# A change to a kernel

A Trainium2 kernel in Tile. Each change is traced through the code before it is run; then its result is given, and at the end why.

## The inputs

From the reference program:

~~~python
D_MODEL = 2048
BATCH = 1
SEQ = 256
DEPTH = 1
HEAD_DIM = 128
N_HEADS = D_MODEL // HEAD_DIM
N_KV_HEADS = 4
ROPE_DIM = HEAD_DIM // 4
ROPE_THETA = 500000.0
N_IDX_HEADS = 16
IDX_DIM = 64
IDX_ROPE_DIM = IDX_DIM // 4
TOPK_MAX = 256
Q_BLOCK = 128
D_RNN = (4 * D_MODEL // 3) // 256 * 256
LRU_BLOCKS = 16
LRU_BLOCK = D_RNN // LRU_BLOCKS
CONV_WIDTH = 4
LRU_C = 8.0
D_FF = (8 * D_MODEL // 3 + 255) // 256 * 256
LN_EPS = 1e-5
DN_ALPHA = (2.0 * DEPTH) ** 0.25
DN_BETA = (8.0 * DEPTH) ** -0.25
IN_WIDTHS = (N_HEADS * HEAD_DIM, N_KV_HEADS * HEAD_DIM, N_KV_HEADS * HEAD_DIM,
             N_IDX_HEADS * IDX_DIM, IDX_DIM, N_IDX_HEADS, D_RNN, D_RNN, 2 * D_MODEL)
IN_TOTAL = sum(IN_WIDTHS)
kernel_name = "hybrid_dsa_rglru_macaron_deepnorm"
_drawn_inputs = setup_inputs
def setup_inputs(seed: int = 0) -> dict:
    key = jax.random.key(seed)
    ks = jax.random.split(key, 24)
    f32 = jnp.float32
    L = DEPTH
    def nrm(k, shape, fan_in, mult=1.0):
        return jax.random.normal(k, shape, f32) * (fan_in ** -0.5) * mult
    def gain(k):
        return 1.0 + 0.02 * jax.random.normal(k, (L, D_MODEL), f32)
    def bias(k, n):
        return 0.02 * jax.random.normal(k, (L, n), f32)
    u = jax.random.uniform(ks[13], (L, D_RNN), f32, minval=0.9, maxval=0.999)
    s = u ** (1.0 / LRU_C)
    lru_lambda = jnp.log(s) - jnp.log1p(-s)
    return {
        "x": jax.random.normal(ks[0], (BATCH, SEQ, D_MODEL), f32),
        "positions": jnp.tile(jnp.arange(SEQ, dtype=jnp.int32)[None, :], (BATCH, 1)),
        "ffn1_w_in": nrm(ks[1], (L, D_MODEL, 2 * D_FF), D_MODEL),
        "ffn1_w_out": nrm(ks[2], (L, D_FF, D_MODEL), D_FF, DN_BETA),
        "ln1_g": gain(ks[3]),
        "ln1_b": bias(ks[4], D_MODEL),
        "w_in": nrm(ks[5], (L, D_MODEL, IN_TOTAL), D_MODEL),
        "conv_w": nrm(ks[6], (L, CONV_WIDTH, D_RNN), CONV_WIDTH),
        "conv_b": bias(ks[7], D_RNN),
        "lru_wa": nrm(ks[8], (L, LRU_BLOCKS, LRU_BLOCK, LRU_BLOCK), LRU_BLOCK),
        "lru_ba": bias(ks[9], D_RNN),
        "lru_wx": nrm(ks[10], (L, LRU_BLOCKS, LRU_BLOCK, LRU_BLOCK), LRU_BLOCK),
        "lru_bx": bias(ks[11], D_RNN),
        "lru_lambda": lru_lambda,
        "w_attn_branch": nrm(ks[12], (L, N_HEADS * HEAD_DIM, D_MODEL), N_HEADS * HEAD_DIM),
        "w_rnn_branch": nrm(ks[14], (L, D_RNN, D_MODEL), D_RNN),
        "w_out": nrm(ks[15], (L, D_MODEL, D_MODEL), D_MODEL, DN_BETA),
        "ln2_g": gain(ks[16]),
        "ln2_b": bias(ks[17], D_MODEL),
        "ffn2_w_in": nrm(ks[18], (L, D_MODEL, 2 * D_FF), D_MODEL),
        "ffn2_w_out": nrm(ks[19], (L, D_FF, D_MODEL), D_FF, DN_BETA),
        "ln3_g": gain(ks[20]),
        "ln3_b": bias(ks[21], D_MODEL),
    }
def setup_inputs(seed=0):
    import zlib
    import numpy as np
    out = dict(_drawn_inputs(seed))
    spreads = {}
    factors = {'ln1_g': 2.724,
     'conv_b': 4.052,
     'lru_ba': 45.345,
     'lru_bx': 34.224,
     'ln2_g': 2.877,
     'ln2_b': 2.797,
     'ln3_g': 8.268,
     'ln3_b': 7.957}
    for name, (base, spread) in spreads.items():
        noise = np.random.default_rng([zlib.crc32(name.encode()), seed]).standard_normal(out[name].shape)
        drawn = base * np.exp(spread * noise) if base else spread * noise
        out[name] = __import__('jax').numpy.asarray(drawn.astype(out[name].dtype))
    for name, factor in factors.items():
        out[name] = (out[name] * factor).astype(out[name].dtype)
    return out
~~~

## The kernel

This version passes the check below. Parts that the changes do not touch are left out, as marked.

~~~python
from collections import deque
from contextlib import ExitStack
import concourse.bass as bass
import concourse.tile as tile
from concourse import mybir
from concourse._compat import with_exitstack
F32 = mybir.dt.float32
F32R = mybir.dt.float32r
I32 = mybir.dt.int32
AF = mybir.ActivationFunctionType
OP = mybir.AluOpType
AX = mybir.AxisListType.X
P = 128
S = 256
D = 2048
FF = 5632
NK = D // P
NKF = FF // P
NB = 4
NBK = NKF // NB
# ... lines 21 to 26 left out
ALPHA = 2.0 ** 0.25
# ... lines 28 to 40 left out
for _k, _w in (("ln1_g", NK), ("ln1_b", NK), ("ln2_g", NK), ("ln2_b", NK), ("ln3_g", 4), ("ln3_b", 4), ("conv_w", 4 * NR),
               ("conv_b", NR), ("ba", NR), ("bx", NR), ("lam", NR)):
    COLS[_k] = (_n, _w)
# ... lines 44 to 49 stand in the diff
K0_BUFS = 4
K1_BUFS = 3
# ... lines 52 to 57 left out
QUARTERS = {"P1": 0, "Q5": 1, "P6": 3, "P2": 2}
ORDER = (0, 1, 3, 2)
BEFORE = {"Q5": ("P1", 0, 1), "P6": ("Q5", 0, 3), "Q4": ("P2", 0, 2)}
# ... lines 61 to 88 stand in the diff
    forms = [(f, q) for q in chunks for f in FORMS]
    lead = len(plain) - len(forms) if lead is None else lead
    plan, plain = plain[:lead], plain[lead:]
    for f in forms:
        plan += [f] + plain[:1]
        plain = plain[1:]
    return plan
MIXED = {"wG": {nb: mixed_plan(NK, (0,)) for nb in WGA},
         "wab": {nb: mixed_plan(NH, (0,), 2) for nb in WAB},
# ... lines 98 to 106 stand in the diff
LAG_LN = 3
WARM = 10
WARM_END = 13
PIECE = 1024
class Weights:
    def __init__(self, nc, pool, pieces, on_piece):
        self.nc, self.pool, self.on_piece = nc, pool, on_piece
# ... lines 114 to 119 stand in the diff
        self.done = set()
        self.hl = {}
        self.loaded = 0
        self.split = 0
        self.cur = -1
        self.limit = None
        self.step = PIECE
# ... lines 127 to 133 stand in the diff
    def load_to(self, i):
        nc = self.nc
# ... lines 136 to 142 stand in the diff
                        t = self.fast_pool.tile([P, PIECE], F32, name=f"k{j}_{self.loaded}", tag=f"k{j}",
                                                bufs=(K0_BUFS, K1_BUFS)[j])
                    else:
                        t = self.pool.tile([P, PIECE], F32, name=f"raw{self.loaded}", tag="raw", bufs=RAW_BUFS)
                    nc.sync.dma_start(t, ap)
                    self.quarter[form[1], j] = t
            elif k not in self.raw:
                n = ap.shape[1]
                if form in QUADS.values():
                    t = [self.small(f"rq{self.loaded}_{j}") for j in range(4)]
                elif n == S:
                    t = self.pool.tile([P, 3 * P], F32, name=f"raw{self.loaded}", tag="at", bufs=2)
                else:
                    t = self.pool.tile([P, PIECE], F32, name=f"raw{self.loaded}", tag="raw", bufs=RAW_BUFS)
# ... lines 157 to 164 left out
                self.raw[k] = t
            self.loaded += 1
    def ahead(self, n=AHEAD):
        i = self.cur
        while n and i + 1 < len(self.pieces):
# ... lines 170 to 172 left out
    def add(self, q, i, j):
        v = self.quarter[q, i]
        self.nc.vector.tensor_tensor(v, v, self.quarter[q, j], op=OP.add)
# ... lines 176 to 182 stand in the diff
                    if (before, q) not in self.done:
                        return
                    self.done.remove((before, q))
                    self.add(q, a, b)
                    if f == "Q4":
# ... lines 188 to 193 stand in the diff
            t = self.quarter[q, 0]
        elif form == "Q3":
            t = self.quarter[q, 3]
        elif form == "P2":
            t = self.quarter[q, 2]
        else:
            t = self.quarter.pop((q, 1 if form == "P7" else 0))
        return t
    def small(self, name):
        return self.pool.tile([P, 512], F32, name=name, tag="u", bufs=U_BUFS)
    def quads(self, k, form):
        v = self.nc.vector
        b = self.raw[k]
        if form == QUADS["p1q3"]:
            t = self.sums[k] = [self.small(f"wq{self.split}_{j}") for j in range(2)]
# ... lines 209 to 220 left out
    def split_to(self, i, step=None):
        nc = self.nc
        step = step or self.step
        while self.split <= min(i, len(self.pieces) - 1):
            form = self.pieces[self.split][1]
            self.load_to(self.split)
# ... lines 227 to 233 stand in the diff
            if form in QUADS.values():
                parts = [(b, *(x[:, f * 512:(f + 1) * 512] for x in (h, l)))
                         for f, b in enumerate(self.quads(k, form))]
            elif form:
                src = self.wide(self.split, *form)
                parts = [(src, h, l)]
            else:
                parts = [tuple(x[:, q:min(n, q + step)] for x in (self.raw[k], h, l)) for q in range(0, n, step)]
            for src, hp, lp in parts:
# ... lines 243 to 249 stand in the diff
                    self.quarter.pop((q, 3))
                self.done.add(form)
            elif form in LASTS:
                del self.raw[k]
            self.split += 1
    def unit(self, n):
        if self.cur < 0 or self.off == self.size(self.cur):
            self.hl.pop(self.cur, None)
# ... lines 258 to 262 left out
            self.on_piece()
# ... lines 264 to 268 left out
class Background:
    def __init__(self):
        self.lanes = {}
    def add(self, lane, gen, width=1):
        self.lanes.setdefault(lane, [deque(), [], width])[0].append(gen)
    def step(self):
        for lane in list(self.lanes):
            queue, active, width = self.lanes[lane]
            for g in list(active):
                if next(g, StopIteration) is StopIteration:
                    active.remove(g)
            if len(active) < width and queue:
                g = queue.popleft()
                if next(g, StopIteration) is not StopIteration:
                    active.append(g)
    def busy(self, lane):
        return lane in self.lanes and bool(self.lanes[lane][0] or self.lanes[lane][1])
    def drain(self, *lanes):
        while any(self.busy(l) for l in lanes):
            self.step()
class Lazy:
    def __init__(self, n, per, make, ahead=1):
        self.n, self.per, self.make, self.ahead = n, per, make, ahead
        self.tiles = []
        self.made = 0
        self.halves = None
    def __len__(self):
        return self.n
    def __getitem__(self, k):
        while self.made < min(self.n // self.per, k // self.per + 1 + self.ahead):
            self.tiles += self.make(self.made)
            self.made += 1
        return self.tiles[k]
@with_exitstack
def tile_layer(ctx, tc, x_fm, x_tm, pos, f1a, f1o, wA, wki, wB, wG, lru, lru_x, wab, wrb, wo, f2a, f2o,
# ... lines 304 to 309 stand in the diff
    count = [0]
    def name(s):
        count[0] += 1
        return f"{s}{count[0]}"
    def U(s="u", dt=F32):
# ... lines 315 to 322 stand in the diff
        return pool.tile(shape, dt, name=s)
    def CB():
        return psum.tile([P, 512], F32, name=name("mm"), tag="mm", bufs=2)
    def OB():
        return psum.tile([P, 512], F32, name=name("ob"), tag="ob", bufs=2)
# ... lines 328 to 333 left out
        return [CB(), CB()] if turn[0] else [OB(), OB()]
    def BP():
# ... lines 336 to 348 stand in the diff
                s, nb, i = next(fills)
                k = NB * s + i
# ... lines 351 to 357 stand in the diff
        ap = {}
        for f, k in plan:
            if f == "c":
                pieces.append((w[:, k * 512:k * 512 + PIECE], None))
            else:
                if k not in ap:
                    ap[k] = w[:, k * 2048:(k + 1) * 2048]
                pieces.append((ap[k], QUADS[f]))
    def blocks(key, w, order):
        for nb in order:
            if nb in MIXED[key]:
                mixed(w[nb], MIXED[key][nb])
            else:
                plain([w[nb]])
    a_order = (6, 7, None, 4, 5, 0, 1, 2, 3)
    ffn_pieces(f1a, f1o, 1)
    for b in a_order:
        plain([wki if b is None else wA[b]])
# ... lines 376 to 378 left out
    for i in range(NR + LAG):
        if i < NR:
            plain([wB[RX + i], wB[RG + i]])
        if i == NR:
            plain([wG[4]])
        if i >= LAG:
            g, c = divmod(i - LAG, TPG)
            plain([lru[g][:, c * 2 * P:(c + 1) * 2 * P]])
    plain(wG[4 + nb] for nb in range(1, 4))
# ... lines 388 to 394 stand in the diff
    tri = C([P, P], "tri")
    G.memset(tri, 0.0)
# ... lines 397 to 400 left out
    def split_x(k2):
        r = []
        for c in range(2):
            src = xraw[k2][:, c * S:(c + 1) * S]
            hl = UHL("xs")
            A.activation(hl[:, 0], src, AF.Copy)
            V.tensor_tensor(hl[:, 1], src, hl[:, 0], op=OP.subtract)
            r.append(hl)
# ... lines 409 to 414 left out
    for _ in range(WARM):
        T.matmul(warm[:, :P], tri, tri, start=True, stop=True)
    cols = C([P, NCOLS], "cols")
# ... lines 418 to 421 left out
    G.iota(jp, pattern=[[1, P]], base=0, channel_multiplier=-1)
# ... lines 423 to 438 left out
        V.tensor_scalar(ident, jp, 0.0, None, op0=OP.is_equal)
# ... lines 440 to 446 left out
        V.tensor_tensor(tmp, tri, ident, op=OP.mult)
        V.tensor_reduce(own, tmp, axis=AX, op=OP.add)
        V.tensor_scalar(tri, tri, own, NEG, op0=OP.is_gt, op1=OP.mult)
# ... lines 450 to 485 left out
        V.tensor_tensor(ya, lam, n, op=OP.max)
        V.tensor_scalar(ya, ya, 86.0, None, op0=OP.min)
        V.tensor_scalar(n, ya, 1.4426950408889634, 12582912.0, op0=OP.mult, op1=OP.add)
        V.tensor_scalar(n, n, 12582912.0, None, op0=OP.subtract)
        yield
        r = SM(NR)
        V.scalar_tensor_tensor(r, n, 0.693359375, ya, op0=OP.mult, op1=OP.subtract)
# ... lines 493 to 503 left out
        V.tensor_tensor(e, e, bi.bitcast(F32), op=OP.mult)
        z = SM(NR)
        z2 = SM(NR)
        V.tensor_scalar(z, e, 2.0, None, op0=OP.add)
        V.reciprocal(z, z)
        V.tensor_tensor(z, z, e, op=OP.mult)
        V.tensor_tensor(z2, z, z, op=OP.mult)
# ... lines 511 to 516 left out
        V.tensor_tensor(q, q, z, op=OP.mult)
        V.scalar_tensor_tensor(q, q, 2.0, y, op0=OP.mult, op1=OP.add)
        V.tensor_scalar(sp2, q, LRU_C / 4, None, op0=OP.mult)
        V.tensor_scalar(sp4, q, -LRU_C / 2, None, op0=OP.mult)
    xs = Lazy(NK, 2, split_x, 0)
# ... lines 522 to 532 left out
    xs.ahead = 2
# ... lines 534 to 539 left out
    def left(src, forms, k, new=None):
# ... lines 541 to 549 left out
        V.tensor_tensor(l, s, h, op=OP.subtract)
        forms[k] = h, l
    def left_x(forms):
        for _ in range(7):
# ... lines 554 to 560 left out
    xf = {}
    bg.add("main", later(first_consts(), W.last.ins))
    bg.add("main", later(left_x(xf), W.last.ins))
    Y = [[None] * 4 for _ in range(2)]
    def load_x():
        for _ in range(9):
            yield
        for nb in range(4):
            for t in range(2):
                Y[t][nb] = U("y")
                nc.sync.dma_start(Y[t][nb], x_tm[t * P:(t + 1) * P, nb * 512:(nb + 1) * 512])
            ready.add(nb)
            yield
    bg.add("y", load_x())
    def row(v, nb, s):
        t = U(s)
# ... lines 577 to 583 stand in the diff
        for nb in range(4):
            gr, br = row(g, nb, "gr"), row(b, nb, "br")
            yield
            for t in range(2):
                y = Y[t][nb]
# ... lines 589 to 597 stand in the diff
        return v.rearrange("p (b c h) -> p b c h", h=2, c=4)
    def mmB(ps, x, w, first, last):
        T.matmul(ps, w[0], turns(x.rearrange("p a t -> p (a t)")), start=first, stop=False)
        T.matmul(ps[:, :S], w[1], turns(x[:, 0]), start=False, stop=last)
    def blockB(x):
        ps = MM()
        for k in range(len(x)):
            mmB(ps, x[k], W.unit(P), k == 0, k == len(x) - 1)
        return ps
    def three(ps, xh, xl, w, start, stop, seeded=False):
        h, l = (v.rearrange("p (a h c) -> p a c h", h=2, c=P) for v in w)
        T.matmul(ps, xh, h, start=start, stop=False, skip_group_check=seeded)
        T.matmul(ps, xh, l, start=False, stop=False, skip_group_check=seeded)
        T.matmul(ps, xl, h, start=False, stop=stop, skip_group_check=seeded)
    def tokens(ps, x, t, w, start, stop, seeded=False):
# ... lines 613 to 615 left out
        ln, x.halves = x.halves, None
        W.step = 512
        base = W.cur + 1
        W.limit = base + AHEAD
# ... lines 620 to 626 left out
        W.step = PIECE
# ... lines 628 to 631 left out
        W.limit = None
    def blockF(x, forms, plan, bank):
        c = e = None
        seen = set()
        last = {f: i for i, (f, k) in enumerate(plan)}
        top = max(last["c"], last.get("p2", 0)), max(last["c"], last.get("q4p6", 0))
        first = next(k for f, k in plan if f == "c")
        for i, (form, k) in enumerate(plan):
# ... lines 640 to 674 left out
    def sop(forms, q, i):
        return lambda r: tuple(v[:, i * P:(i + 1) * P] for v in forms[2 * q + r])
# ... lines 677 to 684 stand in the diff
        def banks(t):
            if not c[t]:
                c[t] = [(CB, OB)[t]() for _ in range(2)]
            return c[t]
        def first(k, end):
            ws = [W.unit(512) for _ in range(2)]
            for t in range(2):
                for j in range(2):
                    tokens(banks(t)[j], x[k], t, ws[j], k == 0, k == NK - 1)
            for t in range(2 if end else 0):
                s = U("z")
                urgent(A.activation, s, c[t][0], AF.Silu)
                urgent(V.tensor_tensor, s, s, c[t][1], op=OP.mult)
                done(0, t, s)
        def plain(n, k, end):
# ... lines 700 to 716 stand in the diff
                     "Q4": ("E", xop(x, k, 1, 1)), "Q5": ("D", sop(forms, k, 0)), "P6": ("A", sop(forms, k, 1)),
                     "P7": ("A", sop(forms, k, 2))}[form]
            ps = bank[n]
# ... lines 720 to 722 left out
            for r in range(2):
                three(ps[b], *op(r), W.unit(512), new and r == 0, end and r == 1, form not in ("P1", "Q5"))
            if not end:
                return
            if form == "P1":
                ps["A"] = CB()
                urgent(A.activation, ps["A"], ps["B"], AF.Copy, scale=-1.0)
            elif form == "Q5":
                z[n]["d"] = U("zd")
                urgent(A.activation, z[n]["d"], ps["D"], AF.Copy)
            elif form == "P6":
                z[n]["u"] = U("zu")
                urgent(A.activation, z[n]["u"], ps["A"], AF.Copy)
            elif form == "P7":
                ps["E"] = CB()
                urgent(A.activation, ps["E"], ps["A"], AF.Copy, scale=-1.0)
        skip = 0
# ... lines 740 to 746 stand in the diff
            if form == "o":
                fill()
            elif n == 0:
                first(k, end)
            elif form == "c":
# ... lines 752 to 757 stand in the diff
        p1, p6, p7, q5 = e[0][:, :S], e[0][:, S:], e[1][:, :S], e[1][:, S:]
        z, w, f = U("zm"), U("wm"), U("fm")
# ... lines 760 to 768 left out
        V.tensor_tensor(w, w, f, op=OP.add)
        return [[v[:, t * S:(t + 1) * S] for v in (z, w)] for t in range(2)]
    def column_block(x, forms, plan):
        if plan:
            return blockM(x, forms, plan)
# ... lines 774 to 777 left out
    def form_task(x, forms, k, new):
        f = U("f")
        for c in range(2):
            hl = x[2 * k + c]
            V.tensor_tensor(f[:, c * S:(c + 1) * S], hl[:, 0], hl[:, 1], op=OP.add)
        left(f, forms, k, new)
        yield
    def make_forms(x, new):
        forms = {}
# ... lines 787 to 789 left out
    def blockA(x, ps=None, finish=None, lag=0, ln=None, banks=None):
        seeded = ps is not None
        ps = ps or banks or pair()
# ... lines 793 to 803 left out
        for k0, k1 in ranges:
# ... lines 805 to 817 left out
    def sumB(ps, s=None):
# ... lines 819 to 826 left out
        return V.tensor_tensor(turns(dst), ordered(src), turns(sub), op=OP.subtract)
    def split(dst, f):
        A.activation(dst[:, 0], f, AF.Copy)
        V.tensor_tensor(dst[:, 1], f, dst[:, 0], op=OP.subtract)
    stats = {}
    def new_stats():
        stats["st"] = [pool.tile([P, 24], F32, name=name("st"), tag="st", bufs=2) for _ in range(2)]
    class Norm:
        last = False
        eps = 4.0 * EPS
        def chain(self, t):
# ... lines 838 to 841 left out
            V.tensor_scalar(ve, mv[:, 1:2], self.eps, None, op0=OP.add)
            G.tensor_tensor(r, ve, mhalf, op=OP.pow)
# ... lines 844 to 850 stand in the diff
            self.hs.halves = self
        def half(self, t):
            with tc.high_priority():
                self.emit(t)
        def emit(self, t):
            if t == 0:
                self.first = [UHL("hs") for _ in range(8)]
                self.f = [[U("f") for _ in range(2)] if self.forms is not None and nb in FAST else None
                          for nb in range(2)]
            for nb in range(2):
                self.norm(nb, t)
                ps = BP()
                for j in range(4):
                    T.transpose(ps[:, j * P:(j + 1) * P], Y[t][nb][:, j * P:(j + 1) * P], ident)
# ... lines 865 to 892 left out
        def block(self, nb):
# ... lines 894 to 896 left out
            hs = []
            for c2 in range(2):
                ps = BP()
                for c in range(2):
                    for t in range(2):
                        T.transpose(ps[:, c * S + t * P:c * S + (t + 1) * P],
                                    Y[t][nb][:, (2 * c2 + c) * P:(2 * c2 + c + 1) * P], ident)
                fast = self.forms is not None and nb in FAST
                fs = U("f") if fast else None
                for c in range(2):
                    hl = UHL("hs")
                    f = fs[:, c * S:(c + 1) * S] if fast else T1()
                    self.out(nb * 4 + c2 * 2 + c, hl, f, ps[:, c * S:(c + 1) * S])
                    hs.append(hl)
# ... lines 911 to 917 stand in the diff
        def __init__(self, g, b):
            self.g, self.b = g, b
        def product(self, x, sums):
            rows = [(row(self.g, nb, "gr"), row(self.b, nb, "br")) for nb in range(3)]
            ps = sums()
            with tc.manual_schedule():
                n = len(x)
                ws = []
                for k in range(n):
                    ws.append(W.unit(512))
# ... lines 928 to 931 left out
                self.turned(0)
                warm = BP()
                for _ in range(WARM_END):
# ... lines 935 to 955 left out
        def turned(self, t):
            ps = BP()
            for j in range(4):
                T.transpose(ps[:, j * P:(j + 1) * P], Y[t][3][:, j * P:(j + 1) * P], ident)
            o = U("o")
            for j in range(4):
                d, c = o[:, j * P:(j + 1) * P], ps[:, j * P:(j + 1) * P]
                A.activation(d, c, AF.Identity, scale=col("ln3_g", j), bias=col("ln3_b", j))
            nc.sync.dma_start(out[t, 3], o)
# ... lines 965 to 974 left out
    def columns(x, forms):
        n = len(x)
        turn[0] = 0
        for nb in range(3):
            banks = pair()
            if nb == 2:
                last = opened(pair())
            plan = MIXED["wo"].get(nb)
            if plan:
                ps = blockM(x, forms, plan, banks)
            else:
                for k in range(n):
                    w = W.unit(512)
# ... lines 988 to 991 left out
        return last
    def out_product(x, ln, ps):
        def end(t):
            with tc.high_priority():
                V.bn_stats(stats["st"][t][:, 18:24], ps[t])
                ln.chain(t)
# ... lines 998 to 1004 stand in the diff
                yield
            ps = BP()
            for k in range(NB):
                T.transpose(ps[:, k * P:(k + 1) * P], z[:, k * P:(k + 1) * P], ident)
            h, l = U("gh", F32R), U("gl", F32R)
            urgent(A.activation, h, ps, AF.Copy)
            urgent(V.tensor_tensor, l, ps, h, op=OP.subtract)
            g[n][t] = h, l
        def G(n, k):
            return lambda t: tuple(v[:, k * P:(k + 1) * P] for v in g[n][t])
        fills = deque(FILLS)
        open_ps = []
        def seed():
            s, nb, _ = fills[0]
            open_ps[:] = OB(), OB()
            assert nb in ready
            for t in range(2):
                A.activation(open_ps[t], Y[t][nb], AF.Copy, scale=2.0 if s else 2.0 * scale)
        def fill():
            if not open_ps:
                seed()
            s, nb, k0 = fills.popleft()
            for k in (k0, k0 + 1):
                w = W.unit(512)
                for t in range(2):
                    tokens(open_ps[t], G(s, k), t, w, False, k == NB - 1, True)
            if k0 + 2 == NB:
                for t in range(2):
                    A.activation(Y[t][nb], open_ps[t], AF.Copy, scale=0.5)
# ... lines 1034 to 1040 stand in the diff
        before = [G(NBK - 2, k) for k in range(NB)]
        def add(ps, x, first, stop):
            for k, v in enumerate(x):
                w = W.unit(512)
                for t in range(2):
                    tokens(ps[t], v, t, w, first and k == 0, stop and k == NB - 1)
        def sums():
            ps2 = [OB(), OB()]
            add(ps2, before, True, False)
            bg.drain("gate")
# ... lines 1051 to 1056 left out
            last = opened([CB(), CB()])
            add(ps2, final, False, True)
            summed(2, [[p] for p in ps2])
            return last
        if ln.last:
            ln.product(before + final, sums)
# ... lines 1063 to 1074 stand in the diff
        return mpool.tile([P, 512], dt, name=name(s), tag="ga", bufs=8)
    qT, kT, v, qiT = [None] * 8, [None] * 2, [None] * 2, [None] * 4
    kiT = C([P, S], "kiT")
    wi = C([P, 2, NIH], "wi")
    bias, score = (pool.tile([P, 3 * P], F32, name=n, tag="at", bufs=2) for n in ("bias", "score"))
# ... lines 1080 to 1088 left out
        V.tensor_tensor(a, t1, cb, op=OP.mult)
        V.tensor_tensor(b, t2, sb, op=OP.mult)
        V.tensor_tensor(d, t2, cb, op=OP.mult)
        V.tensor_tensor(e, t1, sb, op=OP.mult)
        V.tensor_tensor(t1, a, b, op=OP.subtract)
        V.tensor_tensor(t2, d, e, op=OP.add)
# ... lines 1095 to 1125 left out
        ps = BP()
# ... lines 1127 to 1137 left out
        ps = BP()
# ... lines 1139 to 1179 left out
        V.tensor_scalar(bt, sc, TAKEN, NEG, op0=OP.not_equal, op1=OP.mult)
# ... lines 1181 to 1183 left out
    done = set()
    pair_T, parts = {}, {}
    def head(h):
# ... lines 1187 to 1191 left out
        ps = BP()
# ... lines 1193 to 1210 left out
        ps = BP()
# ... lines 1212 to 1224 left out
        V.tensor_tensor(queries(pl), src, queries(ph), op=OP.subtract)
# ... lines 1226 to 1230 left out
        ps = BP()
# ... lines 1232 to 1257 left out
        ps = blockA(hs)
# ... lines 1259 to 1272 left out
    ga, forms = [], None
    for nb in range(4):
        if WGA and nb == WGA[0]:
            forms = make_forms(hs, QG)
        ps = column_block(hs, forms, MIXED["wG"].get(nb))
# ... lines 1278 to 1281 left out
    bg.drain("rope", "qk", "head")
    forms = make_forms(ya, QG) if WAB else None
    for nb in range(4):
        ps = column_block(ya, forms, MIXED["wab"].get(nb))
# ... lines 1286 to 1325 left out
        for gate in range(2):
# ... lines 1327 to 1333 left out
        for gate in range(2):
# ... lines 1335 to 1337 left out
        for gate in range(2):
            T.matmul(ps[:, gate * S:(gate + 1) * S], w[:, (2 + gate) * P:(3 + gate) * P], x, start=not gate, stop=False)
    def strips(ps, tiles, w):
        for gate in range(2):
# ... lines 1342 to 1345 left out
    def lru_gates(i, ps):
# ... lines 1347 to 1354 left out
        last = A.activation(vw[:, :S], r, AF.Tanh, scale=sp2[:, i:i + 1], bias=sp2[:, i:i + 1])
# ... lines 1356 to 1358 left out
    def gates(nb, banks=None):
        ps = blockA(hs, banks=banks)
# ... lines 1361 to 1363 left out
    xgs, xcs, tiles, lxs, pairs = {}, {}, [], [], []
    for j in range(NR + LAG):
# ... lines 1366 to 1391 left out
        if j >= LAG:
# ... lines 1393 to 1399 left out
            if c == TPG - 1:
# ... lines 1401 to 1404 left out
                last = lru_gates(k, ps)
# ... lines 1406 to 1408 left out
    for nb in range(1, 4):
        gates(nb)
    hs = None
    bg.drain("rec")
    mg = [None] * NK
    def merged(nb):
        for _ in range(4):
            yield
        for c2 in range(2):
# ... lines 1418 to 1422 left out
            for c in range(2):
                hl = (GA if c2 == 0 else QG if nb < 3 else U)("mg", F32R).rearrange("p (a t) -> p a t", a=2)
                split(hl, ps[:, c * S:(c + 1) * S])
                mg[4 * nb + 2 * c2 + c] = hl
            yield
    forms, mforms = make_forms(yr, U) if WRB else None, None
    for nb in range(4):
        if WO and nb == 3:
            mforms = make_forms(mg, U)
        ps = column_block(yr, forms, MIXED["wrb"].get(nb))
        for t in range(2):
            d = gr[nb][t]
            for o, p in matched(d, ps[t]):
                V.scalar_tensor_tensor(o, o, 1.0, p, op0=OP.add, op1=OP.mult)
# ... lines 1437 to 1458 stand in the diff
        return w
    def f_out(w):
        return c(w.reshape(NKF, P, 4, 2, P, 2).transpose(2, 1, 0, 3, 5, 4)).reshape(4, P, NKF * 512)
    def a_blocks(w):
        nk, n = w.shape[0] // P, w.shape[1] // 512
        return c(w.reshape(nk, P, n, 2, P, 2).transpose(2, 1, 0, 3, 5, 4)).reshape(n, P, nk * 512)
# ... lines 1465 to 1468 left out
    def quartered(key, w):
        for nb, plan in MIXED[key].items():
            for q in {k for f, k in plan if f in FORMS}:
                v = w[nb, :, q * 2048:(q + 1) * 2048]
                v[:] = c(v.reshape(P, 2, 4, 256).transpose(0, 2, 1, 3)).reshape(P, 2048)
        return w
# ... lines 1475 to 1477 left out
    xs = slots(x[0])
# ... lines 1479 to 1486 left out
    for g in range(GRP):
# ... lines 1488 to 1490 left out
        for m in (wa, wx):
# ... lines 1492 to 1494 left out
            d.append(diag.reshape(P, P))
        lr.append(np.stack(u, 1).reshape(P, -1))
        lx.append(np.concatenate([m[g, n, :P, P:] for m in (wa, wx) for n in range(4)] + d, axis=1))
    def pc(vec, n):
        return vec.reshape(n, P).T
    cols = np.concatenate([pc(ln1_g[0], NK), pc(ln1_b[0], NK), pc(ln2_g[0], NK), pc(ln2_b[0], NK), pc(ln3_g[0, 1536:], 4), pc(ln3_b[0, 1536:], 4)]
                          + [pc(regrouped(conv_w[0, k]), NR) for k in range(4)]
                          + [pc(regrouped(a[0]), NR) for a in (conv_b, lru_ba, lru_bx, lru_lambda)], axis=1)
# ... lines 1503 to 1513 stand in the diff
    import numpy as np
    import concourse.bacc as bacc
    from concourse.bass_utils import run_bass_kernel_spmd
    arrays = _layout(**{k: np.asarray(v) for k, v in inputs.items()})
    nc = bacc.Bacc("TRN2", target_bir_lowering=False, num_devices=1)
    args = [nc.dram_tensor(k, a.shape, mybir.dt.from_np(a.dtype), kind="ExternalInput").ap()
            for k, a in arrays.items()]
    args.append(nc.dram_tensor("out", (2, 4, P, 512), F32, kind="ExternalOutput").ap())
# ... lines 1522 to 1527 left out
    return y.reshape(S // 8, 2, 4, D).transpose(0, 2, 1, 3).reshape(1, S, D)
~~~

## The check

Each version is built for the chip and then run in the instruction-level simulator with its race detector on. The run must end, and the outputs must be finite and agree with the reference within bounds. A version can fail by a data race, a semaphore race, a deadlock, NaN or inf, wrong values, a read of memory that it has not written, or a refusal by the build. The simulator fills memory that was never written with NaN and refuses most reads of bytes that still belong to an earlier tile. Tile gives a tile its slot at its first write; tiles of one tag take their slots in the order in which the code first writes them, while other ready work may be reordered; a deadlock over slots is found when the kernel is built.

## Change 1, to the kernel above

~~~diff
--- before.py
+++ after.py
@@ -44,6 +44,7 @@
     _n += _w
 NCOLS = _n
 LAG = 2
+PRE_STEPS = 2
 U_BUFS = 49
 T_BUFS = 8
 RAW_BUFS = 6
@@ -61,28 +62,39 @@
 SUMS = 2
 PIECE = 1024
 FAST = (1, 2, 3)
+MADE = {1: (1,), **{n: (0, 3) for n in range(2, 8)}}
 WGA, WAB, WRB, WO = (), (0, 1, 2, 3,), (0, 1, 2, 3,), (0, 1, 2,)
 STEADY = ("o H P6 o Q3 P6 Q3 o P6 o Q3 P2 o P7 o P7 "
           "P7 P2 P2 c Q4 o Q4 h c Q4 h o h c h h c")
 EARLY = ("c c c c c c c c c c c c c c c c",
-         "P1 P1 Q5 Q5 P6 Q3 P6 Q3 o o P2 P7 o P7 o P2 c o c o c Q4 c Q4 c h c h c h c h h c")
+         "P1 P1 Q5 Q5 P6 Q3 P6 Q3 o o P2 P7 o P7 o P2 c o c o c Q4 c Q4 c h c h c h c h h c h h")
+FOUR = ("o H P6 o P6 Q3 P6 P6 o Q3 o P7 Q3 P7 o P7 Q3 P7 P2 o P2 Q4 h P2 o Q4 h h P2 o Q4 h h Q4 h h")
 LAST = "o H o P6 Q3 P6 Q3 o o P6 Q3 P2 P7 P7 P7 P2 P2 c Q4 Q4 c Q4 c c o o"
-def wide_plan():
+def chunks(layer, n):
+    if n == 0:
+        return ()
+    if n == 1:
+        return FAST[:2]
+    return (1, 0, 2, 3) if layer == 2 and len(MADE.get(n, ())) == 2 else FAST
+def wide_plan(layer):
     def fast(n):
-        return FAST[:2] if n == 1 else FAST
+        return chunks(layer, n) if n < NBK else ()
     def group(n, *items):
         return [(n, f, fast(n)[i]) for f, i in items if i < len(fast(n))]
     def head(n):
-        return group(n, ("P1", 0), ("Q5", 0), ("P1", 1), ("Q5", 1), ("P1", 2), ("Q5", 2)) if n < NBK else []
+        return group(n, *((f, i) for i in range(4) for f in ("P1", "Q5")))
+    def steps(n):
+        return LAST if n == NBK - 1 else EARLY[n] if n < 2 else FOUR if len(fast(n)) == 4 else STEADY
     plan = []
     for n in range(NBK):
         fill = [(n, "o", 0)]
-        h = head(n + 1)
-        plain = [(n, "c", k) for k in range(NK) if n == 0 or k // 4 not in fast(n)]
+        h = head(n + 1)[:-1]
+        plain = [(n, "c", k) for k in range(NK) if k // 4 not in fast(n)]
         left = {}
-        for f in (LAST if n == NBK - 1 else EARLY[n] if n < 2 else STEADY).split():
+        for f in steps(n).split():
             i = left[f] = left.get(f, -1) + 1
-            plan += fill if f == "o" else plain[i:i + 1] if f == "c" else h[i:i + 1] if f == "h" else head(n)[5:] if f == "H" else group(n, (f, i))
+            plan += (fill if f == "o" else plain[i:i + 1] if f == "c" else h[i:i + 1] if f == "h"
+                     else head(n)[-1:] if f == "H" else group(n, (f, i)))
     return plan
 def mixed_plan(n, chunks, lead=None):
     plain = [("c", k) for q in range(n // 4) if q not in chunks for k in (4 * q, 4 * q + 2)]
@@ -98,9 +110,13 @@
          "wrb": {nb: mixed_plan(NR, (0,)) for nb in WRB},
          "wo": {nb: mixed_plan(NK, (0,)) for nb in WO}}
 FILLS = [(n, nb, k) for n in range(NBK - 1) for nb in range(4 if n < NBK - 2 else 2) for k in (0, 2)]
-PLAN = wide_plan()
-assert sum(f == "o" for _, f, _ in PLAN) == len(FILLS), (sum(f == "o" for _, f, _ in PLAN), len(FILLS))
-assert len(set(PLAN)) == len(PLAN) - sum(f == "o" for _, f, _ in PLAN) + len({n for n, f, _ in PLAN if f == "o"})
+PLANS = {layer: wide_plan(layer) for layer in (1, 2)}
+for _layer, _plan in PLANS.items():
+    _own = [p for p in _plan if p[1] != "o"]
+    assert len(_plan) - len(_own) == len(FILLS)
+    assert len(set(_own)) == len(_own)
+    assert set(_own) == {(n, f, k) for n in range(NBK) for k in chunks(_layer, n) for f in ("P1", "P2", "Q3", "Q4", "Q5", "P6", "P7")} | {
+        (n, "c", k) for n in range(NBK) for k in range(NK) if k // 4 not in chunks(_layer, n)}
 FINAL = ((2, NKF - 2 * NB, NKF - NB), (0, NKF - NB, NKF), (1, NKF - NB, NKF), (2, NKF - NB, NKF),
          (3, NKF - 2 * NB, NKF))
 LAG_T, LAG_T0 = 2, 5
@@ -114,6 +130,8 @@
         self.fast_pool = None
         self.pieces = pieces
         self.raw = {}
+        self.made = {}
+        self.last_pool = False
         self.sums = {}
         self.quarter = {}
         self.added = 0
@@ -127,7 +145,9 @@
         self.off = 0
     def key(self, i):
         ap, form = self.pieces[i]
-        return id(ap) if form else i
+        return id(ap) if form and not isinstance(form, tuple) else i
+    def wide_form(self, form):
+        return isinstance(form, tuple) and form[1] not in self.made
     def size(self, i):
         ap, form = self.pieces[i]
         return ap.shape[1] if not form else 512 if form == QUADS["p2"] else PIECE
@@ -136,7 +156,7 @@
         while self.loaded <= min(i, len(self.pieces) - 1):
             ap, form = self.pieces[self.loaded]
             k = self.key(self.loaded)
-            if isinstance(form, tuple):
+            if self.wide_form(form):
                 if form[0] in QUARTERS:
                     j = QUARTERS[form[0]]
                     if j < 2:
@@ -176,7 +196,7 @@
     def sums_to(self, i):
         while self.added <= min(i, self.loaded - 1):
             form = self.pieces[self.added][1]
-            if isinstance(form, tuple):
+            if self.wide_form(form):
                 f, q = form
                 if f in BEFORE:
                     before, a, b = BEFORE[f]
@@ -188,6 +208,8 @@
                         self.quarter.pop((q, 2))
             self.added += 1
     def wide(self, i, form, q):
+        if q in self.made:
+            return self.raw.pop(i)
         self.sums_to(i)
         assert self.added > i
         if form in ("P1", "Q5", "P6"):
@@ -227,7 +249,7 @@
             k = self.key(self.split)
             n = self.size(self.split)
             if n == S:
-                h, l = (self.pool.tile([P, S], F32R, name=f"{c}{self.split}", tag="t", bufs=T_BUFS) for c in ("wh", "wl"))
+                h, l = (self.fast_pool.tile([P, S], F32R, name=f"{c}{self.split}", tag="t", bufs=T_BUFS) for c in ("wh", "wl"))
             else:
                 h = self.pool.tile([P, PIECE], F32R, name=f"wh{self.split}", tag="wh", bufs=HL_BUFS)
                 l = self.pool.tile([P, PIECE], F32R, name=f"wl{self.split}", tag="wl", bufs=HL_BUFS)
@@ -243,7 +265,7 @@
                 nc.scalar.activation(hp, src, AF.Copy)
                 self.last = nc.vector.tensor_tensor(lp, src, hp, op=OP.subtract)
             self.hl[self.split] = (h, l)
-            if isinstance(form, tuple):
+            if self.wide_form(form):
                 f, q = form
                 if f == "Q3":
                     self.add(q, 1, 3)
@@ -304,6 +326,7 @@
                cols_d, ln1_g, ln1_b, ln2_g, ln2_b, ln3_g, ln3_b, out):
     nc = tc.nc
     pool = ctx.enter_context(tc.tile_pool(name="sb", bufs=1))
+    dram = ctx.enter_context(tc.tile_pool(name="dr", bufs=1, space=bass.MemoryType.DRAM))
     psum = ctx.enter_context(tc.tile_pool(name="ps", bufs=1, space=bass.MemoryType.PSUM))
     ctx.enter_context(tc.manual_schedule(engines={mybir.EngineType.PE, mybir.EngineType.SP, mybir.EngineType.Pool}))
     V, A, T, G = nc.vector, nc.scalar, nc.tensor, nc.gpsimd
@@ -315,8 +338,12 @@
         return pool.tile([P, 512], dt, name=name(s), tag="u", bufs=U_BUFS)
     def UHL(s):
         return U(s, F32R).rearrange("p (a t) -> p a t", a=2)
+    def FM(s, dt=F32):
+        return W.fast_pool.tile([P, 512], dt, name=name(s), tag="fm", bufs=4)
     def T1(s="t"):
-        return pool.tile([P, S], F32, name=name(s), tag="t", bufs=T_BUFS)
+        if W.last_pool:
+            return FM(s)[:, :S]
+        return W.fast_pool.tile([P, S], F32, name=name(s), tag="t", bufs=T_BUFS)
     def SM(n, s="s", dt=F32):
         return pool.tile([P, 32], dt, name=name(s), tag="sm", bufs=19)[:, :n]
     def C(shape, s, dt=F32):
@@ -336,13 +363,15 @@
         return psum.tile([P, 512], F32, name=name("bp"), tag="bp", bufs=4)
     bg = Background()
     pieces = []
+    made = {(2, n, k): {f: dram.tile([P, PIECE], F32, name=f"{f}_{n}_{k}", tag=f"{f}_{n}_{k}") for f in ("Q5", "P6", "P7", "Q4")}
+            for n in MADE for k in MADE[n]}
     def plain(aps):
         for ap in aps:
             for o in range(0, ap.shape[1], PIECE):
                 pieces.append((ap[:, o:min(ap.shape[1], o + PIECE)], None))
     def ffn_pieces(fa, fo, layer):
         fills = iter(FILLS)
-        for n, f, k in PLAN:
+        for n, f, k in PLANS[layer]:
             if f == "c":
                 pieces.append((fa[n][:, k * PIECE:(k + 1) * PIECE], None))
             elif f == "o":
@@ -351,7 +380,10 @@
                 pieces.append((fo[nb][:, k * 512:k * 512 + PIECE], None))
             else:
                 o = k * 4 * PIECE + ORDER.index(QUARTERS.get(f, 0)) * PIECE
-                pieces.append((fa[n][:, o:o + PIECE], (f, (layer, n, k))))
+                if f == "Q3" and (layer, n, k) in made:
+                    o = k * 4 * PIECE + ORDER.index(3) * PIECE
+                ap = made.get((layer, n, k), {}).get(f)
+                pieces.append((fa[n][:, o:o + PIECE] if ap is None else ap, (f, (layer, n, k))))
         for nb, k0, k1 in FINAL:
             plain([fo[nb][:, k0 * 512:k1 * 512]])
     def mixed(w, plan):
@@ -388,7 +420,12 @@
     blocks("wrb", wrb, range(4))
     blocks("wo", wo, range(4))
     ffn_pieces(f2a, f2o, 2)
-    W = Weights(nc, pool, pieces, bg.step)
+    pre = Background()
+    def on_piece():
+        bg.step()
+        pre.step()
+    W = Weights(nc, pool, pieces, on_piece)
+    W.made = made
     fast_pool = ExitStack()
     W.fast_pool = fast_pool.enter_context(tc.tile_pool(name="f1", bufs=1))
     xraw = [U("x") for _ in range(NK // 2)]
@@ -577,7 +614,8 @@
         G.dma_start(t, bass.AP(tensor=v.tensor, offset=v.offset + nb * 512, ap=[[0, P], [1, 512]]))
         return t
     ready = set()
-    def residual(g, b):
+    spilled = {}
+    def residual(g, b, spill):
         ready.clear()
         for _ in range(4):
             yield
@@ -589,9 +627,48 @@
                 V.scalar_tensor_tensor(y, y, ALPHA, gr, op0=OP.mult, op1=OP.mult)
                 yield
                 V.scalar_tensor_tensor(y, br, ALPHA, y, op0=OP.mult, op1=OP.add)
+                if spill:
+                    spilled[t, nb] = dram.tile([P, 512], F32, name=name("ys"), tag=f"ys{t}{nb}")
+                    G.dma_start(spilled[t, nb], y)
+                    Y[t][nb] = None
                 if t:
                     ready.add(nb)
                 yield
+    def unspill():
+        for (t, nb), d in spilled.items():
+            Y[t][nb] = U("y")
+            G.dma_start(Y[t][nb], d)
+    def presums():
+        while len(spilled) < 8:
+            yield
+        waiting = deque()
+        def load(n, k, h):
+            t = {}
+            for j in ORDER:
+                t[j] = U("pm")
+                o = (k * 4 + ORDER.index(j)) * PIECE + h * 512
+                G.dma_start(t[j], f2a[n][:, o:o + 512])
+            waiting.append((n, k, h, t))
+        def form():
+            n, k, h, t = waiting.popleft()
+            for f, d, a, b in (("Q5", 0, 0, 1), ("P7", 1, 1, 3), ("P6", 3, 0, 3), ("Q4", 2, 3, 2)):
+                V.tensor_tensor(t[d], t[a], t[b], op=OP.add)
+                yield
+                while not lane["on"]:
+                    yield
+                G.dma_start(made[2, n, k][f][:, h * 512:(h + 1) * 512], t[d])
+                for _ in range(PRE_STEPS - 1):
+                    yield
+        for n in sorted(MADE):
+            for k in MADE[n]:
+                for h in range(2):
+                    load(n, k, h)
+                    yield
+                    if len(waiting) > 1:
+                        yield from form()
+        while waiting:
+            yield from form()
+    lane = {"on": True}
     def turns(v):
         return v.rearrange("p (b h c) -> p b c h", h=2, c=4)
     def ordered(v):
@@ -677,8 +754,14 @@
     def urgent(f, *args, **kw):
         with tc.high_priority():
             f(*args, **kw)
-    def blocksW(x, forms, fill, done):
-        last = {(n, f): i for i, (n, f, k) in enumerate(PLAN)}
+    def blocksW(x, forms, fill, done, layer):
+        plan = PLANS[layer]
+        last = {(n, f): i for i, (n, f, k) in enumerate(plan)}
+        ends = {}
+        for (n, f), i in last.items():
+            if f != "o":
+                for t in (0, 1) if f in ("P1", "P2", "Q3", "Q5", "P6", "c") else (1,):
+                    ends[n, t] = max(ends.get((n, t), 0), i)
         bank = {n: {} for n in range(NBK)}
         z = {n: {} for n in range(NBK)}
         c = [None, None]
@@ -700,17 +783,19 @@
             ws = [W.unit(512) for _ in range(2)]
             for t, j, b in ((0, 0, "B"), (0, 1, "D"), (1, 1, "A"), (1, 0, "E")):
                 tokens(bank[n][b], x[k], t, ws[j], False, end, True)
-            if end:
-                v, ps = z[n], bank[n]
-                s = [U("zs"), U("zs")]
-                urgent(A.activation, s[0], ps["B"], AF.Silu)
-                urgent(A.activation, s[1], ps["E"], AF.Silu)
-                urgent(V.tensor_tensor, v["d"], ps["A"], v["d"], op=OP.add)
-                urgent(V.tensor_tensor, v["u"], ps["D"], v["u"], op=OP.add)
-                urgent(V.tensor_tensor, v["u"], v["u"], s[0], op=OP.mult)
-                done(n, 0, v["u"])
-                urgent(V.tensor_tensor, v["d"], v["d"], s[1], op=OP.mult)
-                done(n, 1, v["d"])
+        def join(n, ts):
+            v, ps = z[n], bank[n]
+            s = {t: U("zs") for t in ts}
+            for t in ts:
+                urgent(A.activation, s[t], ps["BE"[t]], AF.Silu)
+            for t in ts[::-1]:
+                r = v["ud"[t]]
+                urgent(V.tensor_tensor, r, ps["DA"[t]], r, op=OP.add)
+            for t in ts:
+                r = v["ud"[t]]
+                urgent(V.tensor_tensor, r, r, s[t], op=OP.mult)
+                done(n, t, r)
+            if 1 in ts:
                 del bank[n], z[n]
         def product(n, form, k, end):
             b, op = {"P1": ("B", xop(x, k, 0, 0)), "P2": ("B", xop(x, k, 1, 0)), "Q3": ("D", sop(forms, k, 3)),
@@ -740,7 +825,7 @@
         if getattr(x, "halves", None):
             eager(x, banks)
             skip = 4
-        for i, (n, form, k) in enumerate(PLAN):
+        for i, (n, form, k) in enumerate(plan):
             end = i == last[n, form]
             if i < skip:
                 continue
@@ -752,6 +837,10 @@
                 plain(n, k, end)
             else:
                 product(n, form, k, end)
+            if n and form != "o":
+                ts = [t for t in range(2) if i == ends[n, t]]
+                if ts:
+                    join(n, ts)
     def blockM(x, forms, plan, ps=None):
         ps = iter(ps or pair())
         c, e = blockF(x, forms, plan, lambda: next(ps))
@@ -844,7 +933,8 @@
             self.mv.append(mv[:, 0:1])
             self.r.append(r)
     class InnerNorm(Norm):
-        def __init__(self, gk, bk, g, b, forms=None):
+        def __init__(self, gk, bk, g, b, forms=None, spill=False):
+            self.spill = spill
             self.gk, self.bk, self.g, self.b = gk, bk, g, b
             self.hs = Lazy(NK, 4, self.block)
             self.forms = forms
@@ -911,7 +1001,7 @@
                 if fast:
                     bg.add("left", self.left(fs, 2 * nb + c2))
             if nb == 3:
-                bg.add("main", residual(self.g, self.b))
+                bg.add("main", residual(self.g, self.b, self.spill))
             return hs
     class OuterNorm(Norm):
         last = True
@@ -998,7 +1088,7 @@
             A.activation(Y[t][3], ps[t], AF.Copy)
         blockA(x, ps, lambda ps: end(0), LAG_LN, ln)
         end(1)
-    def ffn(x, forms, ln, scale=1.0):
+    def ffn(x, forms, ln, layer, scale=1.0):
         g = [[None, None] for _ in range(NBK)]
         def turned(n, t, z, lag):
             for _ in range(lag):
@@ -1034,7 +1124,7 @@
                 open_ps.clear()
                 if fills:
                     seed()
-        blocksW(x, forms, fill, lambda n, t, z: bg.add("gate", turned(n, t, z, LAG_T if n else LAG_T0), 2))
+        blocksW(x, forms, fill, lambda n, t, z: bg.add("gate", turned(n, t, z, LAG_T if n else LAG_T0), 2), layer)
         new_stats()
         turn[0] = 1
         final = [G(NBK - 1, k) for k in range(NB)]
@@ -1063,12 +1153,13 @@
         else:
             bg.add("main", later(angles(), W.last.ins))
             out_product(before + final, ln, sums())
-    ln = InnerNorm("ln1_g", "ln1_b", ln1_g, ln1_b)
-    ffn(xs, xf, ln, ALPHA)
+    ln = InnerNorm("ln1_g", "ln1_b", ln1_g, ln1_b, spill=True)
+    ffn(xs, xf, ln, 1, ALPHA)
+    pre.add("pre", presums())
     hs = ln.hs
     fast_pool.close()
     mixer = ExitStack()
-    mpool = mixer.enter_context(tc.tile_pool(name="mx", bufs=1))
+    mpool = W.fast_pool = mixer.enter_context(tc.tile_pool(name="mx", bufs=1))
     def QG(s, dt=F32):
         return mpool.tile([P, 512], dt, name=name(s), tag="qg", bufs=6)
     def GA(s, dt=F32):
@@ -1437,22 +1528,32 @@
             V.tensor_tensor(d, d, ga[nb][t], op=OP.add)
         bg.add("merge", merged(nb))
     yr = None
+    while pre.busy("pre"):
+        pre.step()
+    unspill()
     new_stats()
     ln = InnerNorm("ln2_g", "ln2_b", ln2_g, ln2_b, {})
     out_product(mg, ln, columns(mg, mforms))
     mg = None
     mixer.close()
     W.fast_pool = ctx.enter_context(tc.tile_pool(name="f2", bufs=1))
-    ffn(ln.hs, ln.forms, OuterNorm(ln3_g, ln3_b))
+    W.last_pool = True
+    def delayed(n, gen):
+        for _ in range(n):
+            yield
+        yield from gen
+    for k in range(2):
+        bg.add("late", delayed(4 if k else 26, form_task(ln.hs, ln.forms, k, FM)))
+    ffn(ln.hs, ln.forms, OuterNorm(ln3_g, ln3_b), 2)
 def _layout(x, positions, ffn1_w_in, ffn1_w_out, ln1_g, ln1_b, w_in, conv_w, conv_b, lru_wa, lru_ba,
             lru_wx, lru_bx, lru_lambda, w_attn_branch, w_rnn_branch, w_out, ln2_g, ln2_b, ffn2_w_in,
             ffn2_w_out, ln3_g, ln3_b):
     import numpy as np
     def c(a):
         return np.ascontiguousarray(a)
-    def f_in(w):
+    def f_in(w, layer):
         w = c(w.reshape(NK, P, 2, NBK, 2, P, 2).transpose(3, 1, 0, 2, 4, 6, 5)).reshape(NBK, P, NK * PIECE)
-        for n, f, q in PLAN:
+        for n, f, q in PLANS[layer]:
             if f == "P1":
                 v = w[n, :, q * 4 * PIECE:(q + 1) * 4 * PIECE]
                 v[:] = v.reshape(P, 2, 4, 512)[:, :, list(ORDER)].transpose(0, 2, 1, 3).reshape(P, 4 * PIECE)
@@ -1503,11 +1604,11 @@
     return dict(
         x_fm=c(xs.reshape(S, NK, P).transpose(2, 1, 0)).reshape(P, NK * S), x_tm=xs,
         pos=c(slots(positions[0]).reshape(2, P).T),
-        f1a=f_in(ffn1_w_in[0]), f1o=f_out(ffn1_w_out[0]), wA=a_blocks(w[:, :4096]),
+        f1a=f_in(ffn1_w_in[0], 1), f1o=f_out(ffn1_w_out[0]), wA=a_blocks(w[:, :4096]),
         wki=c(ki.reshape(NK, P, P).transpose(1, 0, 2)).reshape(P, 2048), wB=b_blocks(np.concatenate([regrouped(w[:, o:o + RNN]) for o in (4176, 4176 + RNN)], axis=1)),
         wG=quartered("wG", a_blocks(w[:, 4176 + 2 * RNN:])),
         lru=c(np.stack(lr)), lru_x=c(np.stack(lx)), wab=quartered("wab", a_blocks(w_attn_branch[0])), wrb=quartered("wrb", a_blocks(regrouped(w_rnn_branch[0].T).T)),
-        wo=quartered("wo", a_blocks(w_out[0])), f2a=f_in(ffn2_w_in[0]), f2o=f_out(ffn2_w_out[0]), cols_d=c(cols),
+        wo=quartered("wo", a_blocks(w_out[0])), f2a=f_in(ffn2_w_in[0], 2), f2o=f_out(ffn2_w_out[0]), cols_d=c(cols),
         ln1_g=c(ln1_g[0]), ln1_b=c(ln1_b[0]), ln2_g=c(ln2_g[0]), ln2_b=c(ln2_b[0]),
         ln3_g=c(ln3_g[0]), ln3_b=c(ln3_b[0]))
 def kernel(**inputs):
~~~

### Trace

1. Hunks in order.
- `PRE_STEPS`, `MADE`, `FOUR`, `chunks`: chunk plans per layer, and `PLANS` with asserts.
- `Weights`: `made`, `last_pool`, `wide_form`. Made pieces go through tag "raw" instead of `quarter`.
- Tag "t" moves from `pool` to `W.fast_pool`. New tag "fm" has 4 × 2 KiB. New DRAM pool "dr".
- `pieces`: Q5, P6, P7 and Q4 of made chunks point at DRAM tiles.
- A second background, `pre`. `residual` spills Y; `unspill` and `presums` use Pool DMAs.
- `blocksW`: a per-token-half `join`, and indices `ends`.
- Tail: `pre` is drained, `unspill()` runs, and two "late" form tasks are queued. `_layout` takes the layer.

2. Plan counts. `FOUR` has P6, Q3, P7, P2 and Q4 four times each, h seven times, o eight times and no c. `head(n)` for four chunks has 8 items, so `[:-1]` gives 7 and `H` the last Q5. `STEADY` has 5 h, and a three-chunk head gives 5 plus H. `EARLY[1]` now has 7 h, enough for a layer-2 `head(2)`; in layer 1 the extra slices are empty. The o total is 6 + 8·8 + 6 = 76, and FILLS is 9·8 + 4 = 76. Block 7 (FOUR) feeds block 8 with 5 real items. The asserts hold.

3. Do the presums equal the sums they replace? The in-kernel path is: Q5 q0+=q1; P6 q0+=q3; after Q3, q1+=q3 for P7; Q4 q0+=q2. `form` does t0=t0+t1, t1=t1+t3, t3=t0+t3, t2=t3+t2. These give q0+q1, q1+q3, q0+q1+q3 and the sum of four, in the same association. No tile is overwritten after its store: t0, t1, t3 and t2 are each written once. Loads use `(k * 4 + ORDER.index(j)) * PIECE + h * 512`, and layer 2's `f_in` permutes exactly its P1 chunks; (1,1) and (n,0),(n,3) for n=2..7 are all among them. P2 reads slot index 3, the corrected Q3 slot index 2, P1 slot 0. Values agree.

4. Bookkeeping for a made piece. `key` returns i for a tuple form; `load_to` falls to `elif k not in self.raw` and stores a [P,1024] raw tile; `wide` returns `self.raw.pop(i)`. The later branch `if self.wide_form(form)` is false, so neither `done` nor `quarter` is touched, and `sums_to` skips it too. The issuing DMA lines are left out.

5. Can raw's 6 slots lock? In `FOUR`, only unmade chunks 1 and 2 keep q3 from P6 to Q3 and q2 from P2 to Q4. In FOUR: P6#0 holds, Q3#0 frees, P6#2 holds until Q3#2; P2#0 holds until Q4#0, P2#2 until Q4#2. Made pieces are freed at their own split, so fewer slots are pinned than in STEADY. k0 pins at most two old and two new.

6. Are DRAM tiles written before they are read? Both halves of all four forms are stored inside `presums`. `while pre.busy("pre")` finishes it before `columns`. The first made read is in block 1, behind all of wo and 16 plain pieces; `AHEAD` is not printed, but would have to exceed that whole stretch. Tile tracks the DRAM tiles and orders the SP load behind the Pool store; the Trainium skill's DMA page asks for precisely such a completion wait.

7. Could `pre` spin for ever? It yields while `len(spilled) < 8`, and the drain loop does not step `bg`. `residual` is queued when block 3 of ln1 is made, during the mixer's first products, hundreds of pieces earlier, so it has run. `lane["on"]` stays True.

8. Y becomes None after its spill. Its transposes precede the queueing of `residual`; the next printed use is `opened` inside `columns`, after `unspill()` has refilled all eight.

9. Tag "u" slots with Pool in program order: is a pm load stuck behind a slot that only later Pool work frees? At most two loads wait, 8 tiles, and they begin after all 8 Y spills in code order. The occupancy replaces 8 by 8; at `unspill` the pm tiles are dead. No growth.

10. `join` correctness. Old: u = (D+u)·silu(B) for t=0, d = (A+d)·silu(E) for t=1. New: "BE"[t], "DA"[t], "ud"[t] give the same. For t=0, B needs P1,P2,c; D needs Q5,Q3,c; u needs P6: the list holds all. For t=1 every form counts, so `del bank[n]` comes after all uses.

11. PSUM slots. A and E fill the two "mm" banks. In FOUR feeding a four-chunk block, the final P1 (h7) follows the join. For 7→8 it is h5, before Q4#3: its ACT copy into A' must wait for A's release. ACT is not under `manual_schedule`, and Q4#3's matmuls and the join's Silu need nothing from A'; PE needs A' first at the next P6. Work can proceed. The allocating lines 720 to 722 are left out. The gate transposes follow the t=0 join, whose reads free its banks.

12. Fills: the third o of block n starts block n-1, eight pieces into FOUR, while `turned` lags two steps after the last Q4, which itself has two h behind it. g is set.

13. Tag "fm": two form tasks hold h and l, 4 slots for good. T1 also draws on it when `last_pool` is set. Printed layer-2 users are `block`, where nb 2 and 3 are fast and use U, and the early emission of nb 0 in `eager`. The first task runs at its fifth step; `eager` takes four pieces (`skip = 4`), so those T1 tiles precede it in code. The lane has width 1, so the second runs near step 32, while Q5 of chunk 0 for block 2 is near piece 44. `left`'s inner temporary is left out; forms are 512 wide (`i * P`, i to 3), which T1's 256 could not hold.

14. Space: "t" is 8 × 1 KiB leaving `pool`, joining f1 and mx; f2 gets 8 KiB of "fm" instead. Every phase's sum is unchanged. No T1 call stands between `fast_pool.close()` and the reassignment; whether `angles` carries one across is in left-out lines.

15. Operand rules: Pool only issues plain float32 DMAs between SBUF and DRAM, never PSUM, and no cast; the Trainium skill's DMA page allows this. V's adds in `presums` have both operands in SBUF from partition 0.

16. Weighing: no printed line yields a fault. The riskiest new access is the SP read of a made DRAM tile, closed by the `pre.busy` loop ahead of `columns`; after it comes fm's exact four slots, with `left` unseen. The forecast is a pass, with a slot deadlock as the leading alternative.

Verdict before the run: it passes the check (chance of passing: 83 in 100).

### Result

The version passed the check. It also gave the right result on a Trainium2 chip.

## Why change 1 passed

A near version deadlocked:

~~~text
DeadlockException: Deadlock detected!
Tile k1_973_19974 (needed by I-19975, InstDMACopy from kernel.py::167) is waiting for a slot of tag 'k1' of pool 'f2' (bufs=2); all of that tag's slots are held by k1_964_19845, k1_969_19917.
Tile ob1383_20162 (needed by I-20164, InstActivation from kernel.py::1108) is waiting for a slot of tag 'ob' of pool 'ps' (bufs=2); all of that tag's slots are held by ob1372_20023, ob1373_20024.
If the tiles on a line above must be live at the same time, raise bufs= for their tag or give some of them another tag.
  line 1621, in kernel: with tile.TileContext(nc) as tc:
~~~

From that version to this one:

~~~diff
--- before.py
+++ after.py
@@ -132,5 +132,5 @@
         self.raw = {}
         self.made = {}
-        self.bufs = K0_BUFS, K1_BUFS
+        self.last_pool = False
         self.sums = {}
         self.quarter = {}
@@ -162,5 +162,5 @@
                     if j < 2:
                         t = self.fast_pool.tile([P, PIECE], F32, name=f"k{j}_{self.loaded}", tag=f"k{j}",
-                                                bufs=self.bufs[j])
+                                                bufs=(K0_BUFS, K1_BUFS)[j])
                     else:
                         t = self.pool.tile([P, PIECE], F32, name=f"raw{self.loaded}", tag="raw", bufs=RAW_BUFS)
@@ -250,5 +250,5 @@
             n = self.size(self.split)
             if n == S:
-                h, l = (self.pool.tile([P, S], F32R, name=f"{c}{self.split}", tag="t", bufs=T_BUFS) for c in ("wh", "wl"))
+                h, l = (self.fast_pool.tile([P, S], F32R, name=f"{c}{self.split}", tag="t", bufs=T_BUFS) for c in ("wh", "wl"))
             else:
                 h = self.pool.tile([P, PIECE], F32R, name=f"wh{self.split}", tag="wh", bufs=HL_BUFS)
@@ -339,6 +339,10 @@
     def UHL(s):
         return U(s, F32R).rearrange("p (a t) -> p a t", a=2)
+    def FM(s, dt=F32):
+        return W.fast_pool.tile([P, 512], dt, name=name(s), tag="fm", bufs=4)
     def T1(s="t"):
-        return pool.tile([P, S], F32, name=name(s), tag="t", bufs=T_BUFS)
+        if W.last_pool:
+            return FM(s)[:, :S]
+        return W.fast_pool.tile([P, S], F32, name=name(s), tag="t", bufs=T_BUFS)
     def SM(n, s="s", dt=F32):
         return pool.tile([P, 32], dt, name=name(s), tag="sm", bufs=19)[:, :n]
@@ -1156,5 +1160,5 @@
     fast_pool.close()
     mixer = ExitStack()
-    mpool = mixer.enter_context(tc.tile_pool(name="mx", bufs=1))
+    mpool = W.fast_pool = mixer.enter_context(tc.tile_pool(name="mx", bufs=1))
     def QG(s, dt=F32):
         return mpool.tile([P, 512], dt, name=name(s), tag="qg", bufs=6)
@@ -1534,7 +1538,5 @@
     mixer.close()
     W.fast_pool = ctx.enter_context(tc.tile_pool(name="f2", bufs=1))
-    W.bufs = K0_BUFS - 1, K1_BUFS - 1
-    def FM(s, dt=F32):
-        return W.fast_pool.tile([P, 512], dt, name=name(s), tag="fm", bufs=4)
+    W.last_pool = True
     def delayed(n, gen):
         for _ in range(n):
~~~

A place with no slack is tag `k1`, which keeps `bufs=(K0_BUFS, K1_BUFS)[j]`, three slots. From the code: a Q5 load takes a `k1` slot, and only that chunk's P7 pops it. Block 8 is outside `MADE`, so none of its three chunks is made, and each of their Q5s loads into `k1`. Their Q5s fall at h2 and h4 of block 7's `FOUR` and at `H` of block 8, before block 8's first P7. Three slots are therefore live at once.

The near version set `W.bufs = K0_BUFS - 1, K1_BUFS - 1`, two `k1` slots. Its message fits exactly. From h2 to h4 is five pieces (h3, P2, o, Q4, h4), as 964 to 969; from there h5, Q4, o, H is four, as 969 to 973. `k1_973` is block 8's `H`, waiting for a P7 that comes later in the piece order. The `ob` wait is likely a consequence, since fills share that order.

The shrink gave back two 4 KiB tiles, 8 KiB, the size of four 2 KiB `fm` tiles. The passing version finds that 8 KiB elsewhere: tag `t`, 8 × 1 KiB, leaves `pool` for `W.fast_pool`, and `W.last_pool` sends T1 to `fm`, so f2 holds no `t`. That the shrink was made for space is an inference; a version with three slots and the old `t` was not run.

The trace in hindsight. The forecast was right. Step 14 came nearest: its 8 KiB exchange of `t` for `fm` is, on the same inference about space, what lets `k1` stay at three. No step counted `k1`, a tag with no slack; step 16 ranked the DRAM read as riskiest instead.

Step 5 is false in "k0 pins at most two old and two new": block 8 holds three new once its third P1 is loaded, within four slots. Its raw count stands. Step 13's "near piece 44" is off by four: 16 pieces of block 0 and 32 of `EARLY[1]` up to its fourth h make it piece 48, still after step 32, so its argument holds.

Steps 4, 6, 11, 13 and 14 leaned on left-out lines. The pass settles for this build the doubts about `AHEAD`, about `left` against the four `fm` slots, and about a T1 between pools.

To carry over. When a change rearranges a plan or a pool's space, count for every tag that outlives its piece the loads that precede its first release, across the block border, and compare that peak with `bufs`.
